# A change to a kernel

A Trainium2 kernel in raw Bass. Each change is traced through the code before it is run; then its result is given, and at the end why.

## The inputs

From the reference program:

~~~python
D_MODEL = 1024
BATCH = 1
SEQ = 256
DEPTH = 1
MIX_WIDTH = 512
N_BRANCH = 4
MLA_HEADS = 8
QK_NOPE = 64
QK_ROPE = 32
V_HEAD = 64
Q_LORA = 384
KV_LORA = 256
ROPE_THETA = 10000.0
Q_BLOCK = 128
POOL_WINDOWS = (2, 4, 8, 16)
POOL_GROUP = MIX_WIDTH // 4
SSD_HEADS = 8
SSD_HEADDIM = 64
SSD_GROUPS = 2
SSD_STATE = 64
SSD_CHUNK = 128
CONV_WIDTH = 4
SSD_XBC = SSD_HEADS * SSD_HEADDIM + 2 * SSD_GROUPS * SSD_STATE
LRU_BLOCKS = 8
LRU_BLOCK = MIX_WIDTH // LRU_BLOCKS
LRU_C = 8.0
D_FF = 4 * D_MODEL
PLE_DIM = 256
EPS = 1e-6
SPLIT_SIZES = (Q_LORA, KV_LORA, QK_ROPE,
               MIX_WIDTH,
               MIX_WIDTH, SSD_XBC, SSD_HEADS,
               MIX_WIDTH, MIX_WIDTH,
               N_BRANCH * D_MODEL)
IN_COLS = sum(SPLIT_SIZES)
DEPTH_2 = 2
HEAD_DIM = 64
N_HEADS = D_MODEL // HEAD_DIM
ATTN_WIDTH = N_HEADS * HEAD_DIM
ATTN_SCALE = HEAD_DIM ** -0.5
N_MIXERS = 4
ROW_CHUNK = 128
REL_BUCKETS = 32
REL_MAX_DIST = 2048
SB_CLIP = 60.0
NSA_KV_HEADS = 4
def setup_inputs(seed=0):
    out = dict(first_inputs(seed))
    for name, value in second_inputs(seed + 1).items():
        if name != "x":
            out[name + "_2"] = value
    return out
def setup_inputs(seed=0):
    import zlib
    import numpy as np
    out = dict(_drawn_inputs(seed))
    spreads = {}
    factors = {'q_norm': 8.0,
     'kv_norm': 2.879,
     'lru_b_a': 60.42,
     'lru_b_i': 30.833,
     'g_ple': 4.548,
     'rel_table_2': 6.982,
     'ln2_g_2': 8.77,
     'ln2_b_2': 11.67,
     'ssd_conv_b': 4.332}
    for name, (base, spread) in spreads.items():
        noise = np.random.default_rng([zlib.crc32(name.encode()), seed]).standard_normal(out[name].shape)
        drawn = base * np.exp(spread * noise) if base else spread * noise
        out[name] = jnp.asarray(drawn.astype(out[name].dtype))
    for name, factor in factors.items():
        out[name] = (out[name] * factor).astype(out[name].dtype)
    return out
~~~

## The kernel

This version passes the check below. Parts that the changes do not touch are left out, as marked.

~~~python
from contextlib import ExitStack
import numpy as np
import concourse.bass as bass
from concourse import mybir
F32 = mybir.dt.float32
BF16 = mybir.dt.bfloat16
F16 = mybir.dt.float16
I32 = mybir.dt.int32
ALU = mybir.AluOpType
ACT = mybir.ActivationFunctionType
AX = mybir.AxisListType
P = 128
S = 256
T = S // P
D = 1024
KD = D // P
MIX = 512
KM = MIX // P
# ... lines 19 to 27 left out
NE = 16
DE = 256
H2 = 16
# ... lines 31 to 36 left out
W_POW, A_POW = 2.0 ** 8, 2.0 ** 3
SUM_POW = W_POW * A_POW
# ... lines 39 to 43 left out
FF0, DIL0, DOUT0, MOE0, SBI0, SBO0, MOE1 = 24, 43, 61, 63, 87, 93, 95
# ... lines 45 to 70 left out
EXPERT_AT = {x: i for i, x in enumerate(EXPERT_HALVES)}
# ... lines 72 to 139 left out
def build(nc, a, out):
    ctx = ExitStack()
    with ctx:
        sems = {}
        def sig(name):
            if name not in sems:
                sems[name] = ctx.enter_context(nc.semaphore(name))
            return sems[name]
# ... lines 148 to 164 left out
        ps = ctx.enter_context(nc.psum_tensor("ps", [P, 8, 512], F32))
# ... lines 166 to 253 left out
        act16 = hilo(actw)
        sbq16 = hilo(arena[:, 2048:4096])
# ... lines 256 to 271 left out
        q2T = u_q2.rearrange("p (g c s) -> p g c s", g=3, c=KD)
        k2T = take(3 * KD * S).rearrange("p (g c s) -> p g c s", g=3, c=KD)
        v2 = take(3 * T * D).rearrange("p (g t n) -> p g t n", g=3, t=T)
# ... lines 275 to 295 left out
        sb_z, sb_l = sb_sets[0::2], sb_sets[1::2]
        at[0] = 0
        aT_hi, aT_lo = (half(take(KD * S // 2)).rearrange("p (k s) -> p k s", k=KD) for _ in range(2))
# ... lines 299 to 341 left out
        def _(sp):
            def place(h):
                kn, c = HSHAPE[h]
                return w_ring[:, h % RING, 0:kn * c].rearrange("p (k n) -> p k n", k=kn)
# ... lines 346 to 348 left out
            def halves(n, w, c0):
                k0 = 0
                for h in (2 * n, 2 * n + 1):
                    kn, c = HSHAPE[h]
                    place_free(h)
                    sp.dma_start(place(h), w[:, k0:k0 + kn, c0:c0 + c]).then_inc(sig(f"w_landed{h % RING}"), 16)
                    k0 += kn
# ... lines 356 to 401 left out
            sp.dma_start(ln_gb[:, 0, :], bcast(a["g_final"], D)).then_inc(sig("ld_gb"), 16)
# ... lines 403 to 408 left out
            for i in range(8):
                halves(32 + i, a["w_ff2"][0, 512 * i:512 * i + 512, :].rearrange("(k p) n -> p k n", p=P), 0)
# ... lines 411 to 413 left out
            spread = bass.AP(tensor=rel_dram.tensor, offset=1, ap=[[1, P], [384, H2], [1, S]])
            sp.dma_start(rel_spread, spread).then_inc(sig("ld_spread"), 16)
            halves(40, a["w_ple"].rearrange("o (k p) n -> (o p) k n", p=P), 0)
            w = a["w_ple_gate"].rearrange("o (k p) n -> (o p) k n", p=P)
            halves(41, w, 0)
            halves(42, w, 512)
            w = a["dil_w_in_2"].rearrange("o (k p) n -> (o p) k n", p=P)
            def dil_group(g):
                for s in range(6):
# ... lines 423 to 429 stand in the diff
            def gb(m):
                layer, name = m // 2, ("ln1", "ln2")[m % 2]
                sp.wait_ge(sig("x_full"), m + 1)
                if m == 0:
                    sp.wait_ge(sig("dil_pv"), KD)
                sp.dma_start(ln_gb[:, 0, :], bcast(a[name + "_g_2"], D, layer * D)).then_inc(sig("ld_gb"), 16)
                sp.dma_start(ln_gb[:, 1, :], bcast(a[name + "_b_2"], D, layer * D)).then_inc(sig("ld_gb"), 16)
            def experts(layer, n0, gains=None):
# ... lines 438 to 479 left out
            halves(DOUT0, w, 0)
            halves(DOUT0 + 1, w, 512)
            experts(0, MOE0, 0)
# ... lines 483 to 489 stand in the diff
            halves(SBO0 + 1, w, 512)
            experts(1, MOE1)
            gb(3)
# ... lines 493 to 498 left out
        def _(pool):
# ... lines 500 to 533 left out
            for h in range(H2):
                if h == 2:
                    pool.wait_ge(sig("w_lo"), 2 * DOUT0 + 3)
# ... lines 537 to 540 left out
            for m in range(4):
                rsqrt_tiles(6 + m)
                if m < 3:
                    pool.wait_ge(sig("ld_gb"), 16 + 32 * (m + 1))
                    pool.wait_ge(sig(("w_lo", "qkv_out", "w_lo")[m]), (2 * MOE0 + 8, 22, 2 * MOE1 + 8)[m])
# ... lines 546 to 550 left out
        def _(pe):
            def weights(h, later=0):
                pe.wait_ge(sig("w_lo"), h + 1 + later)
                return operands(h)
# ... lines 555 to 560 left out
            def idle_turns(n, bank):
                for _ in range(n):
                    pe.matmul(ps[:, bank, :], zero16[:, 0:P], zero16[:, :], start=True, stop=True)
# ... lines 564 to 571 left out
            def turn_tile(i, t):
                pe.wait_ge(sig(f"xn{t}_ready"), i + 1)
                for k in range(KD):
                    ins = pe.transpose(ps[:, TURN_BANKS[i][t] + k // 4, (k % 4) * P:(k % 4 + 1) * P],
                                       x_norm[:, t, k * P:(k + 1) * P], ident)
                    if k % 2:
                        ins.then_inc(sig("xp_pe"), 1)
            def tile_ready(i):
                return lambda t, b: pe.wait_ge(sig("xp_dve"), 4 * i + 2 * t + b + 1)
            def gemm_tok(n, bank, cols, turn=None, mid=None):
                for b in range(2):
                    if turn is not None:
                        pe.wait_ge(sig("xp_dve"), 4 * turn + 2 + 2 * b)
                    w_h, w_l = weights(2 * n + b)
                    for t in range(T):
                        hi, lo = slice(t * P, (t + 1) * P), slice(S + t * P, S + (t + 1) * P)
                        for k in range(4):
                            kk = 4 * b + k
# ... lines 590 to 595 left out
            def gemm_tiles(n, banks, ready, aT=act16, later=0, mid=None):
                for t in range(T):
                    hi, lo = slice(t * P, (t + 1) * P), slice(S + t * P, S + (t + 1) * P)
                    for s in range(2):
                        for b in range(2):
# ... lines 601 to 603 left out
                            w_h, w_l = operands(h) if t else weights(h, later)
                            for k in range(4):
                                kk = 4 * b + k
# ... lines 607 to 611 left out
                            elif s and b:
                                ins.then_inc(sig("first_tile"), 1)
                            if mid and (t, s, b) in mid:
                                mid[t, s, b]()
            def gemm_T(n, bank, chunks, between=None):
                for b in range(2):
                    w_h, w_l = weights(2 * n + b)
                    for c in range(chunks):
                        o, cols = (c % 2) * S, slice(c * P, (c + 1) * P)
                        for k in range(4):
                            kk = 4 * b + k
                            for i, (v, u) in enumerate(((w_h, 0), (w_h, S), (w_l, 0))):
                                ins = pe.matmul(ps[:, bank + c // 2, o:o + S], v[:, k, cols], act16[:, kk, u:u + S],
                                                start=(kk + i + c % 2 == 0), stop=(kk == KD - 1 and i == 2),
                                                skip_group_check=True)
# ... lines 627 to 644 left out
            for k in range(5):
                src, kk = (cq, k) if k < 3 else (ckv, k - 3)
# ... lines 647 to 667 left out
            for b, k0, kn in ((0, 0, 2), (1, 2, 1)):
                w_h, w_l = weights(10 + b)
                for t in range(T):
                    hi, lo = slice(t * P, (t + 1) * P), slice(S + t * P, S + (t + 1) * P)
                    for h in range(2):
                        c = slice(h * 384, (h + 1) * 384)
                        for k in range(kn):
                            for i, (u, v) in enumerate(((hi, w_h), (hi, w_l), (lo, w_h))):
                                ins = pe.matmul(ps[:, 4 + 2 * t + h, 0:384], cT[:, k0 + k, u], v[:, k, c],
                                                start=(k0 + k + i == 0), stop=(k0 + k == 2 and i == 2),
                                                skip_group_check=True)
# ... lines 679 to 689 left out
            for b in range(2):
                w_h, w_l = weights(14 + b)
# ... lines 692 to 811 left out
            def branch(i, yT, b, t):
                w_h, w_l = weights(2 * (18 + i) + b)
                hi, lo = slice(t * P, (t + 1) * P), slice(S + t * P, S + (t + 1) * P)
                for k in range(2):
                    kk = 2 * b + k
# ... lines 817 to 846 left out
            def split_T(n, aT, bank, ready, later=0):
                for b in range(2):
                    ready(b)
                    w_h, w_l = weights(2 * n + b, later)
                    for c in range(4):
                        for k in range(4):
                            kk = 4 * b + k
                            cols = slice(c * P, (c + 1) * P)
                            pe.matmul(ps[:, bank + c, :], w_h[:, k, cols], aT[:, kk, :], start=(kk == 0), stop=False,
                                      skip_group_check=True)
                            ins = pe.matmul(ps[:, bank + c, 0:S], w_l[:, k, cols], aT[:, kk, 0:S], start=False,
                                            stop=(kk == KD - 1), skip_group_check=True)
                    ins.then_inc(sig("w_used"), 1)
# ... lines 860 to 869 left out
            def ff2(i, b, t, made=False):
                w_h, w_l = (operands if made else weights)(2 * (FF0 + 8 + i) + b)
                for k in range(2):
                    kk = KM * i + 2 * b + k
# ... lines 874 to 880 left out
            for i in range(6):
# ... lines 882 to 885 left out
                if i == 0:
                    pe.wait_ge(sig("ff1_out"), 8)
                    pe.wait_ge(sig("ld_rel"), 48)
                    pe.matmul(ps[0:H2, 5, 0:384], rel_tab, onehot, start=True, stop=True).then_inc(sig("rel_pe"), 1)
# ... lines 890 to 895 left out
            ins.then_inc(sig("first_tile"), 1)
            for i in (6, 7):
                for b in range(2):
                    ff2(i, b, 1, True).then_inc(sig("w_used"), 1)
                if i == 6:
                    pe.wait_ge(sig("pT"), 1)
                    pe.wait_ge(sig("rel_row"), 1)
                    turn_tile(3, 0)
            for t in range(T):
                if t:
                    pe.wait_ge(sig("x_res"), 2)
                for b in range(2):
                    w_h, w_l = operands(80 + b) if t else weights(80 + b)
                    hi, lo = slice(t * P, (t + 1) * P), slice(S + t * P, S + (t + 1) * P)
                    for i, (u, v) in enumerate(((hi, w_h), (hi, w_l), (lo, w_h))):
                        for h in range(2):
                            ins = pe.matmul(ps[:, 2 * t + h, :], pT[:, b, u], v[:, 0, h * 512:(h + 1) * 512],
                                            start=(b + i == 0), stop=(b == 1 and i == 2), skip_group_check=True)
# ... lines 914 to 920 stand in the diff
                    ready(t, b)
# ... lines 922 to 932 stand in the diff
                for j, g in ((0, 2), (1, 1), (0, 0), (1, 2), (0, 1), (1, 0)):
                    r, o = slice(64 * j, 64 * j + 64), 768 * j + S * g
                    if (j, g) == (1, 0):
                        pe.wait_ge(sig("dil_shared"), m + 1)
                    ins = pe.matmul(ps[:, 2 + o // 512, o % 512:o % 512 + S], q2T[r, g, m, P:S], k2T[r, g, m, :],
                                    start=True, stop=True)
                    if (j, g) == (0, 2):
                        ins.then_inc(sig("dil_shared"), 1)
                ins.then_inc(sig("dil_late"), 1)
            def dil_early(m):
                if m:
                    pe.wait_ge(sig("dil_max"), 3 * m)
                for g in range(3):
                    for j in range(2):
                        r = slice(64 * j, 64 * j + 64)
                        ins = pe.matmul(ps[:, j, g * P:(g + 1) * P], q2T[r, g, m, 0:P], k2T[r, g, m, 0:P],
                                        start=True, stop=True)
                ins.then_inc(sig("dil_early"), 1)
            def dil_turn(m, i):
                j, r = i // 3, i % 3
                pe.wait_ge(sig("dil_exp"), 4 * m + 1 + j + (2 if r == 0 else 0))
# ... lines 954 to 963 left out
            def dil_spread(m):
# ... lines 965 to 969 left out
                for t in range(T):
                    for j, r, _ in heads(m):
                        c = 8 * (m % 2) + 4 + (2 if t == 0 else 0) + j
                        ins = pe.matmul(ps[r, 7, S + t * P:S + (t + 1) * P], den[:, c:c + 1].broadcast_to([P, 64]), ident,
                                        start=(t == 0), stop=(t == 1), skip_group_check=True)
                ins.then_inc(sig("dil_r"), 1)
            def dil_pv(m):
# ... lines 977 to 981 left out
                for g in range(3):
                    for kt in range(2):
                        for j, r, c in heads(m):
                            o = g * S + kt * P
                            pe.matmul(ps[r, 7, P:S], v2[:, g, kt, c], dil_e1[m % 3][j][:, o:o + P],
                                      start=(g + kt == 0), stop=(g + kt == 3), skip_group_check=True)
                    for j, r, c in heads(m):
# ... lines 989 to 1000 stand in the diff
            def dil_o_ready(t, b):
                pe.wait_ge(sig("dil_lo"), KD // 2 * (b + 1))
            gemm_tiles(DOUT0, (0, 2), dil_o_ready, mid={(1, 0, 1): lambda: turn_tile(5, 0)})
            def experts(layer, n0, turn):
                def router(t):
                    for k in range(KD):
                        ins = pe.matmul(ps[:, 5, t * NE:(t + 1) * NE], rowsT[:, k, t * P:(t + 1) * P], router_w[:, k, :],
                                        start=(k == 0), stop=(k == KD - 1))
                    return ins
                def products(bank, u_h, u_l, kk, c, w_h, w_l, k):
                    for m, (u, v) in enumerate(((u_h, w_h), (u_h, w_l), (u_l, w_h))):
                        ins = pe.matmul(ps[:, bank, :], u[:, kk, c], v[:, k, :],
                                        start=(kk + m == 0), stop=(kk == KD - 1 and m == 2))
                    return ins
                def gate_up(j, b, t, made=False, part=(0, 1)):
                    for i in part:
                        h = 2 * n0 + EXPERT_AT["up", j, b, i]
                        w_h, w_l = operands(h) if made else weights(h)
# ... lines 1019 to 1022 left out
                def gate_up_few(j, b):
                    c = block_of(j)
                    for i in range(2):
                        w_h, w_l = weights(2 * n0 + EXPERT_AT["up", j, b, i])
# ... lines 1027 to 1047 left out
                def down_few(b, j):
# ... lines 1049 to 1051 left out
                    w_h, w_l = weights(2 * n0 + EXPERT_AT["down", j, b])
                    for f in range(2):
                        c = slice(f * P, (f + 1) * P)
                        for m, (u, v) in enumerate(((hT_hi, w_h), (hT_hi, w_l), (hT_lo, w_h))):
                            for h in range(2):
                                ins = pe.matmul(ps[:, 6 + h, :], u[:, b, c], v[:, f, h * 512:(h + 1) * 512],
                                                start=(b + f + m == 0), stop=(b == 1 and f == 1 and m == 2),
                                                skip_group_check=True)
# ... lines 1060 to 1067 left out
                def down(b, j, tiles=(0, 1)):
                    last = b == 1 and j == NE // 2 - 1
                    pe.wait_ge(sig("moe_hT"), NE * layer + 1 + b + j * 2)
                    w_h, w_l = weights(2 * n0 + EXPERT_AT["down", j, b])
                    for t in tiles:
                        for f in range(2):
                            c = slice(f * S + t * P, f * S + (t + 1) * P)
                            for u, v in ((hT_hi, w_h), (hT_hi, w_l), (hT_lo, w_h)):
                                for h in range(2):
                                    ins = pe.matmul(ps[:, 2 * t + h, :], u[:, b, c], v[:, f, h * 512:(h + 1) * 512],
                                                    start=False, stop=(last and f == 1 and u is hT_lo),
                                                    skip_group_check=True)
                    if last and t == 0:
                        ins.then_inc(sig("first_tile"), 1)
# ... lines 1082 to 1173 left out
                pe.wait_ge(sig("aT_lo"), 4 * layer + 1)
                gate_up(0, 0, 0)
                turn_tile(turn, 1)
# ... lines 1177 to 1186 left out
                pe.wait_ge(sig("aT_lo"), 4 * layer + 2)
                for j in range(NE // 2):
                    pair(j)
# ... lines 1190 to 1197 stand in the diff
                for j in range(2):
                    r, b = slice(64 * j, 64 * j + 64), 2 * (m % 2) + j
                    pe.matmul(ps[:, b, 0:S], k2T[r, 0, m, 0:P], q2T[r, 0, m, :], start=True, stop=True)
                    ins = pe.matmul(ps[:, b, S:384], k2T[r, 0, m, P:S], q2T[r, 0, m, P:S], start=True, stop=True)
                ins.then_inc(sig("sb_z"), 1)
            def sb_r(m):
# ... lines 1204 to 1206 left out
                for j in range(2):
                    pe.matmul(ps[:, 4 + j, 0:384], low, sb_l[m][:, j, :], start=True, stop=False,
                              skip_group_check=True)
                    ins = pe.matmul(ps[:, 4 + j, P:S], ones, sb_l[m][:, j, S:384], start=False, stop=True,
                                    skip_group_check=True)
                ins.then_inc(sig("sb_r"), 1)
            def sb_pv(m):
# ... lines 1214 to 1216 left out
                for kt, q, s in ((0, slice(0, S), slice(0, S)), (1, slice(P, S), slice(S, 384))):
                    for j in range(2):
                        c = 64 * (2 * m + j)
# ... lines 1220 to 1230 stand in the diff
            gemm_tiles(SBO0, (0, 2), sb_o_ready, mid={(1, 0, 1): lambda: turn_tile(7, 0)})
            experts(1, MOE1, 7)
        def turned_tile(eng, copy, i, t, half, done, norm):
            eng.wait_ge(sig("xp_pe"), KD * i + 4 * t + 2 * half + 2)
            for k in range(4):
                c = NPROW + 16 * norm + 4 * half + k
                ins = copy((actT if i == 6 else rowsT)[:, 4 * half + k, t * P:(t + 1) * P],
# ... lines 1238 to 1241 left out
        def _(act):
            def copy(dst, src, scale=1.0, bias=None):
                if bias is not None:
                    return act.activation(dst, src, ACT.Identity, scale=scale, bias=bias)
                return act.activation(dst, src, ACT.Copy, scale=scale)
            def hi(h, used=0, turns=0):
                kn, c = HSHAPE[h]
                act.wait_ge(sig(f"w_landed{h % RING}"), LANDED[h] + turns)
                if hi_free(h) > 0:
                    act.wait_ge(sig("w_used"), hi_free(h) + used)
                copy(hi16(h)[:, 0:kn * c], w_ring[:, h % RING, 0:kn * c], W_POW).then_inc(sig("w_hi"), 1)
# ... lines 1253 to 1264 left out
            def tile_high(i, t, gains):
                for b in range(2):
                    src = ps[:, TURN_BANKS[i][t] + b, :].rearrange("p (k s) -> p k s", k=4)
                    dst = act16[:, 4 * b:4 * b + 4, t * P:(t + 1) * P]
                    act.wait_ge(sig("xp_pe"), KD * i + 4 * t + 2 * b + 2)
# ... lines 1270 to 1278 left out
            copy(x_norm[:, 1, :], x_norm[:, 1, :], rstd[:, 1:2]).then_inc(sig("xn1_ready"), 1)
# ... lines 1280 to 1290 left out
            copy(cq, bank_pair(0, 384), 1.0 / SUM_POW).then_inc(sig("out_by_act"), 1)
# ... lines 1292 to 1294 left out
            copy(up, bank_pair(2, 512), 1.0 / SUM_POW).then_inc(sig("out_by_act"), 1)
# ... lines 1296 to 1303 left out
            act.activation(z_silu, bank_pair(3, 512), ACT.Silu, scale=1.0 / SUM_POW).then_inc(sig("out_by_act"), 1)
# ... lines 1305 to 1325 left out
            act.activation(lru_g, ps[:, 0:2, :].rearrange("p b (c s) -> p (b c) s", c=2), ACT.Gelu_apprx_tanh,
                           scale=1.0 / SUM_POW).then_inc(sig("out_by_act"), 1)
            act.wait_ge(sig("qT_pe"), 1)
            copy(qT[0:QKD, :, :], ps[0:QKD, 4:8, :].rearrange("p b (h s) -> p (b h) s", h=2)).then_inc(sig("qT"), 1)
# ... lines 1330 to 1339 left out
            copy(kT[0:QKD, :, :], ps[0:QKD, 4:8, :].rearrange("p b (h s) -> p (b h) s", h=2)).then_inc(sig("kT"), 1)
# ... lines 1341 to 1352 left out
            def xs_out():
                act.wait_ge(sig("xs_pe"), 1)
                copy(xs_tok, ps[:, 6:8, :]).then_inc(sig("xs_tok"), 1)
# ... lines 1356 to 1423 left out
            def banks(s):
                v = ps[:, 4 * (s % 2):4 * (s % 2) + 4, :]
                return v[:, :, 0:S], v[:, :, S:2 * S]
# ... lines 1427 to 1448 left out
            copy(bias_h, rel_spread[:, :, ::-1]).then_inc(sig("bias_h"), 1)
            tile_high(3, 1, "g_ple")
            def ple_gate(dst, src):
                act.activation(dst, src, ACT.Sigmoid, scale=1.0 / SUM_POW).then_inc(sig("ple_gate"), 1)
            act.wait_ge(sig("first_tile"), 3)
# ... lines 1454 to 1460 left out
            ple_gate(x_norm[:, 1, 512:], ps[:, 7, :])
            hi(88)
            hi(89)
# ... lines 1464 to 1482 stand in the diff
                act.activation(e, e, ACT.Exp, bias=mx8[:, 4 * (m % 2) + c:4 * (m % 2) + c + 1],
                               accum_out=den[:, 8 * (m % 2) + c:8 * (m % 2) + c + 1]).then_inc(sig("dil_exp"), 1)
            def dil_back(m, i):
                act.wait_ge(sig("dil_turn"), 6 * m + i + 1)
                j, r = i // 3, i % 3
                e = dil_e0[m % 3][j] if r == 0 else dil_e1[m % 3][j][:, 384 * (r - 1):384 * r]
                copy(e, ps[:, 5 + i % 2, 0:384]).then_inc(sig("dil_eT_act"), 1)
            def dil_spread(m):
                act.wait_ge(sig("dil_r"), m + 1)
                if m:
                    act.wait_ge(sig("dil_lo"), m)
                copy(dil_o, ps[:, 7, S:2 * S]).then_inc(sig("dil_rc"), 1)
# ... lines 1495 to 1501 stand in the diff
                if i == 3:
                    hi(2 * MOE0 - 1)
            def experts(layer, n0, turn):
                def split(r, j=0):
                    if 6 * j + r < 3 * NE:
                        hi(2 * n0 + 6 * j + r)
                def next_split(h, j):
                    if j < NE // 2 - 1:
                        split(h, j)
                    elif layer == 0 and h < 8:
                        hi(2 * SBI0 + h - 6)
                def tile_rounded(t):
                    turned_tile(act, copy, turn, t, 0, "xp_act", 2 * layer)
                    act.wait_ge(sig("xp_dve"), 4 * turn + 2 * t + 2)
                    act.drain()
                    copy(aT_hi[:, :, t * P:(t + 1) * P], rowsT[:, :, t * P:(t + 1) * P], A_POW).then_inc(sig("aT_hi"), 1)
# ... lines 1518 to 1525 left out
                def silu(b, j):
                    act.wait_ge(sig("w_used"), 2 * n0 + EXPERT_AT["up", j, b, 1] + 1)
# ... lines 1528 to 1533 left out
                def h_high(b, j):
                    act.wait_ge(sig("moe_hT_pe"), NE * layer + 1 + b + j * 2)
                    n, bank = S if by_slots(j) else 2 * S, 4 + (b if few(j) else 2 * b)
                    copy(hT_hi[:, b, 0:n], ps[:, bank, 0:n]).then_inc(sig("moe_hT_hi"), 1)
                def y_high(j):
                    act.wait_ge(sig("w_used"), 2 * n0 + EXPERT_AT["down", j, 1] + 1)
                    copy(y_hi, ps[:, 6:8, :].rearrange("p b n -> p (b n)"), A_POW / SUM_POW).then_inc(sig("moe_y_hi"), 1)
                def gathered(q):
# ... lines 1542 to 1549 left out
                    copy(xg_hi[:, k, c], y_rows[q % 2], A_POW).then_inc(sig("route_act"), 1)
# ... lines 1551 to 1583 left out
            experts(0, MOE0, 5)
            for t in range(T):
                turned_tile(act, copy, 6, t, 0, "xp_act", 1)
                act.wait_ge(sig("xp_dve"), 4 * 6 + 2 * t + 2)
                act.drain()
                copy(sbq16[:, :, t * P:(t + 1) * P], actT[:, :, t * P:(t + 1) * P], A_POW).then_inc(sig("aT_hi"), 1)
                if t == 0:
# ... lines 1591 to 1597 stand in the diff
            def sb_high(m):
                act.wait_ge(sig("sb_pv"), m + 1)
                copy(act16[:, m, 0:S], ps[:, 6 + m % 2, 0:S], A_POW).then_inc(sig("sb_hi"), 1)
            for g in range(H2 // 4 + 2):
                new, old = (2 * g, 2 * g + 1) if g < H2 // 4 else (), (2 * g - 4, 2 * g - 3) if g >= 2 else ()
# ... lines 1603 to 1606 left out
                    sb_exp(m)
                    if m:
                        sb_high(m - 1)
                if new:
# ... lines 1611 to 1616 stand in the diff
            experts(1, MOE1, 7)
        @block.vector
        def _(dve):
            def scaled(dst, src, scale, bias=None):
                if bias is not None:
                    return dve.tensor_scalar(dst, src, scale, bias, ALU.mult, ALU.add)
                return dve.tensor_scalar(dst, src, scale, None, ALU.mult)
            def lo(h, more=0):
                kn, c = HSHAPE[h]
                dve.wait_ge(sig("w_hi"), h + 1 + more)
                dve.scalar_tensor_tensor(out=lo16(h)[:, 0:kn * c], in0=w_ring[:, h % RING, 0:kn * c], scalar=W_POW,
                                         in1=hi16(h)[:, 0:kn * c], op0=ALU.mult, op1=ALU.subtract)\
                    .then_inc(sig("w_lo"), 1)
            def remainder(dst, k, bank, gain):
                return dve.scalar_tensor_tensor(out=dst[:, k, S:2 * S], in0=ps[:, bank, (k % 2) * S:(k % 2) * S + S],
# ... lines 1632 to 1657 left out
            def banks(s):
                v = ps[:, 4 * (s % 2):4 * (s % 2) + 4, :]
                return v[:, :, 0:S], v[:, :, S:2 * S]
# ... lines 1661 to 1687 left out
            mean_square(x_norm, D, 0, junk).then_inc(sig("ms_ready"), 1)
            dve.wait_ge(sig("rstd_ready"), 1)
            scaled(x_norm[:, 0, :], x_norm[:, 0, :], rstd[:, 0:1]).then_inc(sig("xn0_ready"), 1)
# ... lines 1691 to 1762 left out
            def conv_in(dst, first_bank, done=None):
                dve.wait_ge(sig("w_used"), done)
                scaled(dst[:, 0:2, :], ps[:, first_bank, :].rearrange("p (c s) -> p c s", c=2), 1.0 / SUM_POW)
                scaled(dst[:, 2, :], ps[:, first_bank + 1, 0:S], 1.0 / SUM_POW).then_inc(sig("out_by_dve"), 1)
# ... lines 1767 to 2004 left out
            dve.wait_ge(sig("first_tile"), 1)
# ... lines 2006 to 2027 left out
            for i in range(13):
# ... lines 2029 to 2037 left out
                if i == 9:
                    dve.wait_ge(sig("rel_pe"), 1)
                    dve.tensor_copy(rel_row, ps[0:H2, 5, 0:384]).then_inc(sig("rel_row"), 1)
# ... lines 2041 to 2060 left out
            dve.wait_ge(sig("first_tile"), 2)
# ... lines 2062 to 2081 left out
            for _ in range(2):
                dve.engine_nop().then_inc(sig("qkv_out"), 1)
            dve.wait_ge(sig("ple_gate"), 1)
            embedded(0, slice(0, D), ms[:, 0:1])
# ... lines 2086 to 2093 left out
            embedded(1, slice(512, D), ms_part[:, 1, 1:2])
            halves_sum(1)
            rms_sum(1)
            lo(88)
            scale_tile(5, 1)
            lo(89)
# ... lines 2100 to 2127 stand in the diff
                if t:
                    late = ps[:, 2:5, :].rearrange("p b n -> p (b n)")[:, 768 * j:768 * j + 768]
                    dve.tensor_tensor_reduce(dil_e1[m % 3][j].rearrange("p (g s) -> p g s", g=3),
                                             late.rearrange("p (g s) -> p g s", g=3), bm[h % 3], 1.0, -3e38, ALU.add,
# ... lines 2132 to 2140 left out
            def dil_max_late(m, j):
                dve.wait_ge(sig("dil_late"), m + 1)
                dil_negated(dil_sum(m, 1, j), 1)
            def dil_max_early(m):
                dve.wait_ge(sig("dil_early"), m + 1)
                c = dil_sum(m, 0, 0)
                dil_sum(m, 0, 1)
                dil_negated(c, 2)
            def dil_back(m, i):
                dve.wait_ge(sig("dil_turn"), 6 * m + i + 1)
                j, r = i // 3, i % 3
                e = dil_e0[m % 3][j] if r == 0 else dil_e1[m % 3][j][:, 384 * (r - 1):384 * r]
                dve.tensor_copy(e, ps[:, 5 + i % 2, 0:384]).then_inc(sig("dil_eT_dve"), 1)
            def dil_den(m):
                dve.wait_ge(sig("dil_exp"), 4 * m + 4)
# ... lines 2156 to 2159 left out
                dve.wait_ge(sig("dil_pv"), m + 1)
                dve.tensor_tensor(dil_o, ps[:, 7, 0:S], dil_o, ALU.mult).then_inc(sig("dil_o"), 1)
            def dil_low(m):
# ... lines 2163 to 2170 stand in the diff
                if i == 4:
                    lo(2 * MOE0 - 1)
            def last_tile(t):
# ... lines 2174 to 2182 left out
            def norm_add(t, c, src):
                dve.scalar_tensor_tensor(out=x_tok[:, t, c], in0=x_tok[:, t, c], scalar=ALPHA * SUM_POW, in1=src,
# ... lines 2185 to 2210 left out
            def experts(layer, n0, turn):
                m, slot = 2 * layer, (DOUT0, SBO0)[layer]
                def tile_turned(t):
                    turned_tile(dve, scaled, turn, t, 1, "xp_dve", m)
                def tile_rest(t):
                    c = slice(t * P, (t + 1) * P)
                    dve.wait_ge(sig("aT_hi"), 4 * layer + t + 1)
                    dve.scalar_tensor_tensor(out=aT_lo[:, :, c], in0=rowsT[:, :, c], scalar=A_POW, in1=aT_hi[:, :, c],
                                             op0=ALU.mult, op1=ALU.subtract).then_inc(sig("aT_lo"), 1)
# ... lines 2220 to 2226 stand in the diff
                norm_add(1, slice(0, 512), ps[:, 2, :])
                norm_part(1, 0)
                tile_turned(0)
# ... lines 2230 to 2233 left out
                norm_add(1, slice(512, D), ps[:, 3, :])
# ... lines 2235 to 2237 left out
                split(n0, 2)
                tile_turned(1)
                split(n0, 3)
# ... lines 2241 to 2343 left out
                def h_low(b, j):
                    dve.wait_ge(sig("moe_hT_hi"), NE * layer + 1 + b + j * 2)
                    n, bank = S if by_slots(j) else 2 * S, 4 + (b if few(j) else 2 * b)
# ... lines 2347 to 2395 left out
            def split(n0, r, j=0):
                if 6 * j + r < 3 * NE:
                    lo(2 * n0 + 6 * j + r)
            experts(0, MOE0, 5)
            def sbq_tile(t):
                turned_tile(dve, scaled, 6, t, 1, "xp_dve", 1)
            def sbq_rest(t):
                dve.wait_ge(sig("aT_hi"), 3 + t)
                dve.scalar_tensor_tensor(out=sbq16[:, :, S + t * P:S + (t + 1) * P], in0=actT[:, :, t * P:(t + 1) * P],
# ... lines 2405 to 2411 stand in the diff
            dve.wait_ge(sig("w_used"), 2 * (MOE0 + 24))
            norm_add(1, slice(0, D), ps[:, 2:4, :].rearrange("p b n -> p (b n)"))
            dve.wait_ge(sig("xp_act"), 4 * 6 + 2)
# ... lines 2415 to 2418 left out
            lo(2 * SBI0 + 2)
            scale_tile(7, 1, bn_mv[:, 1, 0:1])
            lo(2 * SBI0 + 3)
            sbq_tile(1)
            dve.wait_ge(sig("xp_act"), 4 * 6 + 4)
# ... lines 2424 to 2430 stand in the diff
                dve.scalar_tensor_tensor(out=sb_z[m], in0=ps[:, b:b + 2, 0:384], scalar=-SB_CLIP, in1=sb_top,
                                         op0=ALU.max, op1=ALU.min)
            def sb_ln_in(m):
                dve.drain()
                dve.tensor_scalar(sb_l[m], sb_z[m], LN_TOP, None, ALU.min).then_inc(sig("sb_zc"), 1)
# ... lines 2436 to 2439 left out
                dve.wait_ge(sig("sb_r"), m + 1)
                dve.tensor_tensor(sb_z[m], sb_z[m], ps[:, 4:6, 0:384], ALU.subtract).then_inc(sig("sb_d"), 1)
            def sb_low(m):
# ... lines 2443 to 2449 stand in the diff
            experts(1, MOE1, 7)
# ... lines 2451 to 2457 stand in the diff
                last_tile(t)
_SHAPES_IN = ("x", "p", "positions", "w_in", "w_uq", "w_ukv", "w_pool", "g_final",
              "lru_w_a", "lru_w_i", "w_branch", "w_out", "w_ff1", "w_ff2", "w_ple_gate", "w_ple",
# ... lines 2461 to 2483 left out
~~~

## The check

Each version is built for the chip and then run in the instruction-level simulator with its race detector on. The run must end, and the outputs must be finite and agree with the reference within bounds. A version can fail by a data race, a semaphore race, a deadlock, NaN or inf, wrong values, a read of memory that it has not written, or a refusal by the build. The simulator fills memory that was never written with NaN and refuses most reads of bytes that still belong to an earlier tile. The race detector takes semaphore waits and drains, with what follows from them, as order. Queue order serves between TensorE's matmuls and transposes, except in the row-tile case below; on another engine it does not order a compute instruction's write after an earlier compute instruction's read, whatever the distance. It also counts as data races, when nothing orders them, two engines on one PSUM bank and 32-partition quadrant, reads included; two matmuls from different row tiles of one tiling mode into one bank and quadrant; and two Pool instructions in which different Q7 cores both read or both write the same 16 partitions, the cores being counted from each operand's start partition. A wait on an engine's compute instruction covers its earlier compute instructions. Most reads of SBUF or PSUM bytes last written under another tensor's name are refused, padding included.

## Change 1, to the kernel above

~~~diff
--- before.py
+++ after.py
@@ -423,7 +423,7 @@
                     for i in range(2):
                         h = 2 * (DIL0 + s) + i
                         place_free(h, g * 12)
-                        sp.dma_start(place(h), w[:, 4 * i:4 * i + 4, bass.ds(g * 3 * D + 512 * ((s + 4) % 6), 512)])\
+                        sp.dma_start(place(h), w[:, 4 * i:4 * i + 4, bass.ds(g * 3 * D + 512 * (s if g == 2 else (s + 4) % 6), 512)])\
                             .then_inc(sig(f"w_landed{h % RING}"), 16)
             for g in range(3):
                 dil_group(g)
@@ -483,7 +483,7 @@
             gb(1)
             w = a["sb_w_in_2"].rearrange("o (k p) n -> (o p) k n", p=P)
             for s in range(6):
-                halves(SBI0 + s, w, 512 * ((s + 4) % 6))
+                halves(SBI0 + s, w, 512 * (4, 5, 0, 2, 1, 3)[s])
             gb(2)
             w = a["sb_w_out_2"].rearrange("o (k p) n -> (o p) k n", p=P)
             halves(SBO0, w, 0)
@@ -914,7 +914,7 @@
                     if t:
                         ins.then_inc(sig("w_used"), 1)
             gemm_tiles(41, (4, 6), tile_ready(3), mid={(0, 0, 1): lambda: turn_tile(3, 1), (1, 1, 0): lambda: turn_tile(4, 0)})
-            def qkv(n0, g, base, aT, ready, mid=None):
+            def qkv(n0, g, base, aT, ready, mid=None, last_mid=None):
                 def free(t, b):
                     if b == 0:
                         pe.wait_ge(sig("qkv_out"), base + 1 + t + g * 6)
@@ -922,11 +922,12 @@
                 gemm_tiles(n0, (0, 4), free, aT, g * 12, mid)
                 for s in range(2, 6):
                     pe.wait_ge(sig("qkv_out"), base + 1 + s + g * 6)
-                    split_T(n0 + s, aT, (s % 2) * 4, lambda b: None, g * 12)
+                    split_T(n0 + s, aT, (s % 2) * 4, last_mid if last_mid and s == 5 else lambda b: None, g * 12)
             qkv(DIL0, 0, 0, act16, tile_ready(4), {(0, 1, 0): lambda: turn_tile(4, 1)})
-            with pe.Fori(1, 3) as g:
-                qkv(DIL0, g, 0, act16, lambda t, b: None)
-            pe.wait_ge(sig("qkv_out"), 20)
+            qkv(DIL0, 1, 0, act16, lambda t, b: None)
+            for s in range(4):
+                pe.wait_ge(sig("qkv_out"), 13 + s)
+                split_T(DIL0 + s, act16, (s % 2) * 4, lambda b: None, 24)
             def dil_late(m):
                 if m:
                     pe.wait_ge(sig("dil_max"), 3 * m - 1)
@@ -989,12 +990,30 @@
                         ins = pe.matmul(ps[r, 7, 0:P], v2[:, g, 0, c], dil_e0[m % 3][j][:, g * P:(g + 1) * P],
                                         start=False, stop=(g == 2), skip_group_check=True)
                 ins.then_inc(sig("dil_pv"), 1)
-            for i in range(KD + 2):
-                if i < 2:
-                    idle_turns(8, 7)
+            def last_values(s, bank, b):
+                w_h, w_l = weights(2 * (DIL0 + 4 + s) + b, 24)
+                for t in range(T):
+                    hi, lo = slice(t * P, (t + 1) * P), slice(S + t * P, S + (t + 1) * P)
+                    for k in range(4):
+                        kk = 4 * b + k
+                        for i, (u, v) in enumerate(((hi, w_h), (hi, w_l), (lo, w_h))):
+                            ins = pe.matmul(ps[:, bank + t, :], act16[:, kk, u], v[:, k, :], start=(kk + i == 0),
+                                            stop=(kk == KD - 1 and i == 2), skip_group_check=True)
+                ins.then_inc(sig("w_used"), 1)
+            pe.wait_ge(sig("qkv_out"), 17)
+            last_values(0, 0, 0)
+            pe.wait_ge(sig("qkv_out"), 18)
+            dil_late(0)
+            last_values(0, 0, 1)
+            last_values(1, 5, 0)
+            pe.wait_ge(sig("qkv_out"), 19)
+            dil_early(0)
+            last_values(1, 5, 1)
+            for i in range(1, KD + 2):
                 staged(i, (dil_late, 0))
-                if i < 2:
+                if i == 1:
                     idle_turns(6, 7)
+                    pe.wait_ge(sig("qkv_out"), 20)
                 staged(i, (lambda m: dil_turn(m, 5), 2), (lambda m: dil_turn(m, 0), 1), (dil_early, 0),
                        (lambda m: dil_turn(m, 1), 1), (lambda m: dil_turn(m, 2), 1), (dil_spread, 1), (dil_pv, 2),
                        (lambda m: dil_turn(m, 3), 1), (lambda m: dil_turn(m, 4), 1))
@@ -1190,8 +1209,6 @@
             experts(0, MOE0, 5)
             turn_tile(6, 0)
             idle_turns(8, 4)
-            qkv(SBI0, 0, 18, sbq16, lambda t, b: pe.wait_ge(sig("aT_lo"), 3 + t), {(0, 0, 1): lambda: turn_tile(6, 1)})
-            pe.wait_ge(sig("qkv_out"), 25)
             def sb_scores(m):
                 if m >= 2:
                     pe.wait_ge(sig("sb_zc"), m - 1)
@@ -1220,11 +1237,18 @@
                         ins = pe.matmul(ps[64 * j:64 * j + 64, 6 + m % 2, q], v2[:, 0, kt, c:c + 64],
                                         sb_z[m][:, j, s], start=(kt == 0), stop=(kt == 1), skip_group_check=True)
                 ins.then_inc(sig("sb_pv"), 1)
-            sb_scores(0)
-            pe.wait_ge(sig("qkv_out"), 26)
-            for i in range(H2 // 2 + 6):
-                if 1 <= i < 4:
-                    idle_turns((8, 12, 8)[i - 1], 7)
+            def first_scores(b):
+                if b:
+                    pe.wait_ge(sig("qkv_out"), 25)
+                    sb_scores(0)
+                    sb_scores(1)
+            qkv(SBI0, 0, 18, sbq16, lambda t, b: pe.wait_ge(sig("aT_lo"), 3 + t), {(0, 0, 1): lambda: turn_tile(6, 1)},
+                first_scores)
+            for i in range(1, H2 // 2 + 6):
+                if i == 2:
+                    pe.wait_ge(sig("qkv_out"), 26)
+                if 2 <= i < 4:
+                    idle_turns(4, 7)
                 staged(i, (sb_pv, 6), (sb_scores, -1), (sb_r, 3))
             def sb_o_ready(t, b):
                 pe.wait_ge(sig("sb_lo"), KD // 2 * (b + 1))
@@ -1464,19 +1488,24 @@
             tile_high(4, 1, "g_final")
             act.wait_ge(sig("x_full"), 1)
             hi(90)
+            def qk_out(n0, s, g, keys, part):
+                act.wait_ge(sig("w_used"), 2 * (n0 + s + 1) + g * 12)
+                d = (q2T, k2T)[keys][:, bass.ds(g, 1), 4 * part:4 * part + 4, :]
+                copy(d.rearrange("p o c s -> p (o c) s"), banks(s)[1], (1.0 if keys else 0.125) / SUM_POW)\
+                    .then_inc(sig("qkv_low"), 1)
             def qkv(n0, g, last, unsplit):
                 for s in range(6):
                     if s >= 2:
-                        act.wait_ge(sig("w_used"), 2 * (n0 + s + 1) + g * 12)
-                        d = (q2T, k2T)[s // 2 - 1][:, bass.ds(g, 1), 4 * (s % 2):4 * (s % 2) + 4, :]
-                        copy(d.rearrange("p o c s -> p (o c) s"), banks(s)[1], (0.125 if s < 4 else 1.0) / SUM_POW)\
-                            .then_inc(sig("qkv_low"), 1)
+                        qk_out(n0, s, g, s // 2 - 1, s % 2)
                     for h in (2 * (n0 + s) + 5, 2 * (n0 + s) + 6):
                         if not last or h + 12 * g < unsplit:
                             hi(h, g * 12, g * 32)
             with act.Fori(0, 2) as g:
                 qkv(DIL0, g, False, 0)
-            qkv(DIL0, 2, True, 2 * MOE0 - 1)
+            for s in range(4):
+                qk_out(DIL0, s, 2, s // 2, s % 2)
+                hi(2 * (DIL0 + s) + 5, 24, 64)
+                hi(2 * (DIL0 + s) + 6, 24, 64)
             def dil_exp(m, t, j):
                 act.wait_ge(sig("dil_max"), 3 * m + (3 if t == 0 else 1 + j))
                 e, c = (dil_e0, dil_e1)[t][m % 3][j], (2 if t == 0 else 0) + j
@@ -1495,7 +1524,14 @@
             def dil_high(m):
                 act.wait_ge(sig("dil_o"), m + 1)
                 copy(act16[:, m, 0:S], dil_o, A_POW).then_inc(sig("dil_hi"), 1)
-            for i in range(KD + 2):
+            dil_exp(0, 1, 0)
+            dil_exp(0, 1, 1)
+            hi(2 * DOUT0 + 1)
+            hi(2 * DOUT0 + 2)
+            dil_exp(0, 0, 0)
+            dil_exp(0, 0, 1)
+            dil_back(0, 0)
+            for i in range(1, KD + 2):
                 staged(i, (dil_spread, 2), (lambda m: dil_exp(m, 1, 0), 0), (lambda m: dil_back(m, 2), 1),
                        (lambda m: dil_exp(m, 1, 1), 0), (lambda m: dil_exp(m, 0, 0), 0), (lambda m: dil_exp(m, 0, 1), 0),
                        (dil_high, 2), (lambda m: dil_back(m, 5), 1), (lambda m: dil_back(m, 0), 0))
@@ -1591,7 +1627,12 @@
                     hi(2 * SBI0 + 2)
                     hi(2 * SBI0 + 3)
             hi(2 * SBI0 + 4)
-            qkv(SBI0, 0, True, 2 * MOE1 - 1)
+            for s in range(5):
+                if s >= 2:
+                    qk_out(SBI0, s, 0, s % 2, s // 2 - 1)
+                for h in (2 * (SBI0 + s) + 5, 2 * (SBI0 + s) + 6):
+                    if h < 2 * MOE1 - 1:
+                        hi(h)
             def sb_exp(m):
                 act.wait_ge(sig("sb_d"), m + 1)
                 act.activation(sb_z[m], sb_z[m], ACT.Exp).then_inc(sig("sb_exp"), 1)
@@ -1611,6 +1652,8 @@
                     act.drain()
                 for m in new:
                     act.activation(sb_l[m], sb_l[m], ACT.Ln, bias=1.0).then_inc(sig("sb_ln"), 1)
+                if g == 0:
+                    qk_out(SBI0, 5, 0, 1, 1)
                 if g == 2:
                     hi(2 * MOE1 - 1)
             sb_high(H2 // 2 - 1)
@@ -2100,28 +2143,35 @@
             tile_low(4, 1, "g_final")
             dve.wait_ge(sig("x_full"), 1)
             lo(90)
-            def qkv(n0, g, last, unsplit):
-                for s in range(6):
-                    if s < 2:
-                        if s == 0:
-                            dve.wait_ge(sig("first_tile"), (4 if n0 == DIL0 else 9) + g)
-                        else:
-                            dve.wait_ge(sig("w_used"), 2 * (n0 + 2) + g * 12)
-                        d = v2[:, bass.ds(g, 1), s, :].rearrange("p o n -> p (o n)")
-                        ins = scaled(d, ps[:, 4 * s:4 * s + 2, :].rearrange("p b n -> p (b n)"), 1.0 / SUM_POW)
+            def qk_out(n0, s, g, keys, part, n):
+                d = (q2T, k2T)[keys][:, bass.ds(g, 1), 4 * part:4 * part + 4, :].rearrange("p o c s -> p (o c) s")
+                dve.wait_ge(sig("qkv_low"), n)
+                dve.scalar_tensor_tensor(out=d, in0=banks(s)[0], scalar=(1.0 if keys else 0.125) / SUM_POW,
+                                         in1=d, op0=ALU.mult, op1=ALU.add).then_inc(sig("qkv_out"), 1)
+            def values_out(n0, g):
+                for t in range(T):
+                    if t == 0:
+                        dve.wait_ge(sig("first_tile"), (4 if n0 == DIL0 else 8) + g)
                     else:
-                        d = (q2T, k2T)[s // 2 - 1][:, bass.ds(g, 1), 4 * (s % 2):4 * (s % 2) + 4, :]
-                        d = d.rearrange("p o c s -> p (o c) s")
-                        dve.wait_ge(sig("qkv_low"), (0 if n0 == DIL0 else 12) + s - 1 + g * 4)
-                        ins = dve.scalar_tensor_tensor(out=d, in0=banks(s)[0], scalar=(0.125 if s < 4 else 1.0) / SUM_POW,
-                                                       in1=d, op0=ALU.mult, op1=ALU.add)
-                    ins.then_inc(sig("qkv_out"), 1)
+                        dve.wait_ge(sig("w_used"), 2 * (n0 + 2) + g * 12)
+                    d = v2[:, bass.ds(g, 1), t, :].rearrange("p o n -> p (o n)")
+                    scaled(d, ps[:, 4 * t:4 * t + 2, :].rearrange("p b n -> p (b n)"), 1.0 / SUM_POW)\
+                        .then_inc(sig("qkv_out"), 1)
+                    for h in (2 * (n0 + t) + 5, 2 * (n0 + t) + 6):
+                        lo(h, g * 12)
+            def qkv(n0, g):
+                values_out(n0, g)
+                for s in range(2, 6):
+                    qk_out(n0, s, g, s // 2 - 1, s % 2, s - 1 + g * 4)
                     for h in (2 * (n0 + s) + 5, 2 * (n0 + s) + 6):
-                        if not last or h + 12 * g < unsplit:
-                            lo(h, g * 12)
+                        lo(h, g * 12)
             with dve.Fori(0, 2) as g:
-                qkv(DIL0, g, False, 0)
-            qkv(DIL0, 2, True, 2 * MOE0 - 1)
+                qkv(DIL0, g)
+            for s in range(4):
+                qk_out(DIL0, s, 2, s // 2, s % 2, 9 + s)
+                lo(2 * (DIL0 + s) + 5, 24)
+                if s < 3:
+                    lo(2 * (DIL0 + s) + 6, 24)
             def dil_sum(m, t, j):
                 h, c = 2 * m + j, 4 * (m % 2) + (2 if t == 0 else 0) + j
                 dve.wait_ge(sig("bm"), h + 1)
@@ -2163,8 +2213,20 @@
                 dve.wait_ge(sig("dil_hi"), m + 1)
                 dve.scalar_tensor_tensor(out=act16[:, m, S:2 * S], in0=dil_o, scalar=A_POW, in1=act16[:, m, 0:S],
                                          op0=ALU.mult, op1=ALU.subtract).then_inc(sig("dil_lo"), 1)
+            def last_values_out(s):
+                dve.wait_ge(sig("w_used"), 2 * (DIL0 + 5 + s) + 24)
+                scaled(v2[:, 2, :, 512 * s:512 * s + 512], ps[:, (0, 5)[s]:(2, 7)[s], :], 1.0 / SUM_POW)\
+                    .then_inc(sig("qkv_out"), 1)
             dve.wait_ge(sig("x_full"), 1)
-            for i in range(KD + 2):
+            dil_max_late(0, 0)
+            dil_max_late(0, 1)
+            lo(2 * DOUT0)
+            last_values_out(0)
+            lo(2 * DOUT0 + 1)
+            dil_max_early(0)
+            lo(2 * DOUT0 + 2)
+            last_values_out(1)
+            for i in range(1, KD + 2):
                 staged(i, (lambda m: dil_max_late(m, 0), 0), (dil_den, 1), (lambda m: dil_max_late(m, 1), 0),
                        (lambda m: dil_back(m, 1), 1), (dil_max_early, 0),
                        (dil_scaled, 2), (lambda m: dil_back(m, 3), 1), (lambda m: dil_back(m, 4), 1), (dil_low, 2))
@@ -2220,7 +2282,7 @@
                 split(n0, 0)
                 split(n0, 1)
                 dve.wait_ge(sig("x_full"), m + 1)
-                dve.wait_ge(sig("first_tile"), (7, 10)[layer])
+                dve.wait_ge(sig("first_tile"), (6, 9)[layer])
                 norm_tile(0, ps[:, 0:2, :])
                 scale_tile(6 + m, 0, bn_mv[:, 0, 0:1])
                 dve.wait_ge(sig("w_used"), 2 * slot + 2)
@@ -2405,7 +2467,7 @@
                                          scalar=A_POW, in1=sbq16[:, :, t * P:(t + 1) * P], op0=ALU.mult, op1=ALU.subtract)\
                     .then_inc(sig("aT_lo"), 1)
             dve.wait_ge(sig("x_full"), 2)
-            dve.wait_ge(sig("first_tile"), 8)
+            dve.wait_ge(sig("first_tile"), 7)
             norm_tile(0, ps[:, 0:2, :])
             scale_tile(7, 0, bn_mv[:, 0, 0:1])
             sbq_tile(0)
@@ -2424,7 +2486,12 @@
             dve.drain()
             sbq_rest(1)
             lo(2 * SBI0 + 4)
-            qkv(SBI0, 0, True, 2 * MOE1 - 1)
+            values_out(SBI0, 0)
+            for s in range(2, 5):
+                qk_out(SBI0, s, 0, s % 2, s // 2 - 1, 12 + s - 1)
+                for h in (2 * (SBI0 + s) + 5, 2 * (SBI0 + s) + 6):
+                    if h < 2 * MOE1 - 1:
+                        lo(h)
             def sb_clip(m):
                 dve.wait_ge(sig("sb_z"), m + 1)
                 b = 2 * (m % 2)
@@ -2443,7 +2510,11 @@
                 dve.wait_ge(sig("sb_hi"), m + 1)
                 dve.scalar_tensor_tensor(out=act16[:, m, S:2 * S], in0=ps[:, 6 + m % 2, 0:S], scalar=A_POW,
                                          in1=act16[:, m, 0:S], op0=ALU.mult, op1=ALU.subtract).then_inc(sig("sb_lo"), 1)
-            for i in range(H2 // 2 + 7):
+            for m in range(2):
+                sb_clip(m)
+                sb_ln_in(m)
+            qk_out(SBI0, 5, 0, 1, 1, 16)
+            for i in range(2, H2 // 2 + 7):
                 staged(i, (sb_clip, 0), (sb_sp, 3), (sb_rest, 4), (sb_ln_in, 0), (sb_low, 7))
                 if i == 8:
                     lo(2 * MOE1 - 1)
@@ -2451,7 +2522,7 @@
             dve.wait_ge(sig("x_full"), 4)
             for t in range(T):
                 if t == 0:
-                    dve.wait_ge(sig("first_tile"), 11)
+                    dve.wait_ge(sig("first_tile"), 10)
                 else:
                     dve.wait_ge(sig("w_used"), 2 * (MOE1 + 24))
                 norm_tile(t, ps[:, 2 * t:2 * t + 2, :])
~~~

### Trace

1. Hunks in order.
- SP `dil_group`: for `g == 2` the six column blocks come in order 0..5. SB blocks come as `(4, 5, 0, 2, 1, 3)`.
- PE `qkv` gains `last_mid`. The PE loop over g becomes g=1 unrolled plus four `split_T` for g=2.
- PE `last_values` uses banks 0,1 and 5,6, interleaved with `dil_late(0)` (banks 2-4) and `dil_early(0)` (banks 0,1). The loop starts at 1 with a wait for `qkv_out` 20.
- PE SB: `first_scores` runs inside the s=5 `split_T`. The `qkv_out` 26 wait moves to i=2.
- ACT and DVE: `qk_out`, `values_out`, `last_values_out`; the i=0 stages are written out; SB s=5 output comes later.
- DVE `first_tile` constants after the DIL part drop by one.

2. Weight order. For g=2, s=0..5 fetch q0, q1, k0, k1, v0, v1. ACT and DVE call `qk_out(DIL0, s, 2, s // 2, s % 2)`: s=0 q part 0, s=1 q part 1, s=2 k part 0, s=3 k part 1. `last_values(s)` uses halves of `DIL0 + 4 + s` and writes `512 * s`. For SB, s=2 is q0, s=3 k0, s=4 q1, s=5 k1. The call `s % 2, s // 2 - 1` gives (0,0), (1,0), (0,1), and the late call gives (1,1). Both agree. The Python `g` in `for g in range(3)` makes the conditional legal.

3. `qkv_out` counts. Two `engine_nop` give 2; g=0 ends at 8, g=1 at 14. For g=2, PE waits 13+s. At s=0, 13 means g=1's s=4 is out, so banks 0-3 are free. At s=1, 14 frees banks 4-7. At s=2, 15 and at s=3, 16 follow. Then 17 means s=2 is out, so `last_values(0, 0, 0)` may use banks 0,1. At 18, s=3 is out, so banks 4-7 are free and all q and k exist; `dil_late(0)` on banks 2-4 is covered. At 19 `last_values_out(0)` has read banks 0,1, and `dil_early(0)` follows. At 20 banks 5,6 are free before `dil_turn`. The idle matmuls on bank 7 follow 18, after its last reader.

4. `qkv_low` counts. Two trips give 8; `9 + s` gives 9..12. ACT reads a bank before DVE does, through this wait, so the two engines do not share a bank. SB uses `12 + s - 1` = 13, 14, 15, then 16. ACT's fourth SB increment is the late `qk_out`. Agreement.

5. `w_used` and `first_tile`. The g=2 part gives 8 from `split_T` and 4 from `last_values`, twelve in ascending half order. DVE waits `2 * (DIL0 + 5 + s) + 24`, exactly the second half of that v block. Only g=2's `gemm_tiles` is gone, so `first_tile` loses one: DIL 4, 5; DOUT 6; experts 7; SBI 8; SBO 9; experts 10. The new constants are 6, 7, 8, 9, 10.

6. Halves across the DIL boundary. ACT s=3 splits local +11 and +12 with 24, the latter being `2 * DOUT0` (61 - 43 = 18, so 36 = 12 + 24). Then come `hi(2*DOUT0+1)` and `hi(2*DOUT0+2)`, with `2*MOE0-1` at i=3. DVE stops at +11, then `lo(2*DOUT0)`, +1, +2. The sequence has no gap. Slot mapping by local number was already used up to +14 in the removed call, with 32 landings per twelve halves, so two turns.

7. Can DIL deadlock? PE `last_values(0,0,0)` needs local half 8, split at s=1; half 9 and 10 at s=2; half 11 at s=3 before DVE turns to `dil_max_late`. DVE `dil_max_late(0, 0)` waits `dil_late` 1, issued after 18, which DVE has already raised. Is `bm` ready? `dil_sum` for m=0 needs h=0,1; Pool stops only at h=2 on `w_lo` `2*DOUT0+3`, raised by `lo(2 * DOUT0 + 2)` before DVE asks for h=2 at i=1. ACT `hi(2 * DOUT0 + 1)` follows exps that need `dil_max` 1 and 2. Its `hi_free` is left out, but PE passes 19 without it: `last_values_out(0)` precedes `lo(2*DOUT0+1)`, and half 11 is already split. No cycle.

8. Accumulation. `last_values` starts at `kk + i == 0` and stops at kk=7, one group per bank. `dil_late` between the halves touches other banks, so its start clears nothing of these. `dil_early(0)` writes banks 0,1 only after the group was read. The DVE copy takes `ps[:, 0:2, :]` or `5:7` into `v2[:, 2, :, 512*s:...]`, both [128, 2, 512], with one PSUM input. `dil_pv(0)` comes at i=2, after 20.

9. SB waits. PE base 18: 19, 20 for values, 21..24 for s=2..5. Banks 4-7 are free at 24 (s=3 out). In s=5, b=1 waits 25: s=4 out, so banks 0-3 are free. `sb_scores(0)` and `(1)` write banks 0-3 and read m=0,1, from q0 and k0, both out. `split_T`'s open group lies in banks 4-7. At i=1 `sb_scores(2)` waits `sb_zc` 1 and also needs part 0 only. At i=2, 26 precedes bank 7 idling; at i=3 `sb_r(0)` uses banks 4,5 and `sb_scores(4)` needs k1, all after 26.

10. SB deadlock. PE b=1 needs half 185: `174 + 2*3 + 5` = 185, split at s=3. DVE's 25 comes before its last `lo` calls. DVE clips m=0,1 and raises `sb_zc`; ACT's first g takes them, then `qk_out(SBI0, 5, ...)`; DVE meets 16 and raises 26. The DVE loop resumes at 2, the PE loop at 1 with m=2. No stage is lost or doubled. Halves still end at 188, with 189 later.

11. Overlays. Does anything now write earlier over bytes PE still reads? `sb_clip(0)` and `sb_ln_in` write `sb_z[0..1]` and `sb_l[0..1]` while s=5, b=1 still reads `sbq16 = hilo(arena[:, 2048:4096])`. Formerly every read came first. The layout of `sb_sets` is in lines left out, so overlap is neither shown nor excluded. Likewise `dil_e1[0]` and `dil_e0[0]` are written while `last_values` reads `act16`; `act16` is its own `actw`, and `dil_high` writes it only after `dil_pv`, which is after all `last_values` on PE. The layout of `dil_e*` is unseen too.

12. Weighing. Every printed count, bank and order agrees, and no cycle shows. The riskiest access is DVE's first `sb_z` writes beside the `sbq16` reads, which no printed line closes; it would be a data race if the buffers meet. For PSUM the riskiest is `dil_early(0)` on banks 0,1, closed by `pe.wait_ge(sig("qkv_out"), 19)`. The forecast is a pass, with the unseen layout as the remaining doubt.

Verdict before the run: it passes the check (chance of passing: 75 in 100).

### Result

The version passed the check. It also gave the right result on a Trainium2 chip.

## Why change 1 passed

A near version failed with a data race:

~~~text
PsumBankConflict: PSUM bank conflict (core 0): DVE READ(ps) and the earlier PE WRITE(ps) both use PSUM bank 3, partitions 0-31, and nothing orders them: the earlier instruction is PE instruction #5525 and engine DVE is only synchronized with PE instructions through #5491.
Prior Instruction I-7253 :  PE Matmult out=[dt.float32@ps_set+1536:[[4096, 128], [1, 512]]] in=[dt.bfloat16@zero16_set:[[512, 128], [1, 512]], dt.bfloat16@zero16_set:[[512, 128], [1, 128]]] start_tensor_calc=True stop_tensor_calc=True tile_size=(128, 128) tile_position=(0, 0) 
[cut]
~~~

From that version to this one:

~~~diff
--- before.py
+++ after.py
@@ -1246,8 +1246,8 @@
                 first_scores)
             for i in range(1, H2 // 2 + 6):
-                if i == 3:
+                if i == 2:
                     pe.wait_ge(sig("qkv_out"), 26)
-                if 1 <= i < 4:
-                    idle_turns((2, 4, 2)[i - 1], 3)
+                if 2 <= i < 4:
+                    idle_turns(4, 7)
                 staged(i, (sb_pv, 6), (sb_scores, -1), (sb_r, 3))
             def sb_o_ready(t, b):
~~~

The change issues `sb_scores(0)` and `sb_scores(1)` inside the s=5 `split_T`, so their scores sit in banks 0 to 3 while PE goes on. The easiest place to break is what PE writes next. DVE reads banks 2 and 3 for m=1 in `in0=ps[:, b:b + 2, 0:384]`, `b = 2 * (m % 2)`, and waits only for `sb_z`, which says nothing of a later PE instruction.

The near version issued `idle_turns((2, 4, 2)[i - 1], 3)` from i=1, before any printed wait that covers that read; the only printed wait between, on `w_lo` in `weights`, is met before DVE reaches `sb_clip`. The message shows this: a 128 by 512 matmul of `zero16` into bank 3, and a DVE read that is synchronized with PE only through #5491, not #5525. The DVE instruction is likely `sb_clip(1)`. Each such matmul has `start=True`, so it could also replace scores with zeros (not run as a separate effect).

Here `idle_turns(4, 7)` runs only at i=2 and 3, after `pe.wait_ge(sig("qkv_out"), 26)`. The s=5 `split_T` used banks 4 to 7; ACT reads its share before DVE does, through `qkv_low`, and DVE's read raises `qkv_out` to 26. The next printed user of bank 7 is `sb_pv(1)`, later on PE. The deciding rule, from the check's text and the PSUM page, is that two engines on one bank and quadrant need an order.

The trace in hindsight. Step 9 decided it: "26 precedes bank 7 idling". Its counts hold on recounting: 21 and 22 for the values, 23 to 26 for s=2 to 5. Step 12 ranked other accesses above the idle matmuls and did not ask why bank 7 was chosen.

Step 6 is false in "32 landings per twelve halves": twelve halves make twelve landings; 32 is the rise of one slot's semaphore, two landings of 16. Step 7's "Pool stops only at h=2" and step 11's "`act16` is its own `actw`" rested on left-out lines.

The simulator pass settles step 11's doubt about `sb_z` and `sbq16`, and about `dil_e0` and `dil_e1`, as far as the race detector goes, and step 7's question about `hi_free`.

To carry over. When scores are issued earlier in a PE stream that also holds filler matmuls, check for each filler bank which engine still reads it and which PE wait covers that read before the filler is issued.
